# A change to a kernel

A Trainium2 kernel in Tile. Each change is traced through the code before it is run; then its result is given, and at the end why.

## The inputs

From the reference program:

~~~python
D_MODEL = 1024
BATCH = 1
SEQ = 2048
DEPTH = 1
DEC_BATCH = 1
DEC_SEQ = 32
PAST_LEN = 512
CHUNK = 64
WINDOW = 128
WIN_CHUNKS = WINDOW // CHUNK
BAND = (WIN_CHUNKS + 1) * CHUNK
HEAD_DIM = 64
ATTN_WIDTH = D_MODEL // 2
N_Q_HEADS = ATTN_WIDTH // HEAD_DIM
N_KV_HEADS = 2
GROUP = N_Q_HEADS // N_KV_HEADS
GLA_WIDTH = D_MODEL - ATTN_WIDTH
GLA_HEADS = 4
GLA_DV = GLA_WIDTH // GLA_HEADS
GLA_DK = GLA_DV // 2
GLA_LOWRANK = 16
GLA_TAU = 16.0
D_FF = 4 * D_MODEL
EPS = 1e-6
IN_SIZES = (N_Q_HEADS * HEAD_DIM,
            N_KV_HEADS * HEAD_DIM,
            N_KV_HEADS * HEAD_DIM,
            GLA_HEADS * GLA_DK,
            GLA_HEADS * GLA_DK,
            GLA_HEADS * GLA_DV,
            GLA_WIDTH,
            GLA_LOWRANK)
N_IN = sum(IN_SIZES)
IN_SPLITS = [sum(IN_SIZES[:i + 1]) for i in range(len(IN_SIZES) - 1)]
kernel_name = "hybrid_swa_sink_gla_stream_step"
_drawn_inputs = setup_inputs
def setup_inputs(seed: int = 0) -> dict:
    key = jax.random.key(seed)
    ks = jax.random.split(key, 20)
    f32 = jnp.float32
    nrm = lambda k, shape, s=1.0: jax.random.normal(k, shape, f32) * s
    return {
        "x_prompt": nrm(ks[0], (BATCH, SEQ, D_MODEL)),
        "x_sample": nrm(ks[1], (DEC_BATCH, DEC_SEQ, D_MODEL)),
        "cache_k": nrm(ks[2], (DEPTH, DEC_BATCH, WINDOW, N_KV_HEADS, HEAD_DIM)),
        "cache_v": nrm(ks[3], (DEPTH, DEC_BATCH, WINDOW, N_KV_HEADS, HEAD_DIM)),
        "state_gla": nrm(ks[4], (DEPTH, DEC_BATCH, GLA_HEADS, GLA_DK, GLA_DV)),
        "g_mix": 1.0 + nrm(ks[5], (DEPTH, D_MODEL), 0.02),
        "w_in": nrm(ks[6], (DEPTH, D_MODEL, N_IN), D_MODEL ** -0.5),
        "w_alpha": nrm(ks[7], (DEPTH, GLA_LOWRANK, GLA_HEADS * GLA_DK), GLA_LOWRANK ** -0.5),
        "b_alpha": nrm(ks[8], (DEPTH, GLA_HEADS * GLA_DK), 0.1),
        "g_q": 1.0 + nrm(ks[9], (DEPTH, HEAD_DIM), 0.02),
        "g_k": 1.0 + nrm(ks[10], (DEPTH, HEAD_DIM), 0.02),
        "sinks": nrm(ks[11], (DEPTH, N_Q_HEADS), 0.5),
        "g_gla_out": 1.0 + nrm(ks[12], (DEPTH, GLA_DV), 0.02),
        "w_out": nrm(ks[13], (DEPTH, D_MODEL, D_MODEL), D_MODEL ** -0.5),
        "g_ffn": 1.0 + nrm(ks[14], (DEPTH, D_MODEL), 0.02),
        "w_up": nrm(ks[15], (DEPTH, D_MODEL, D_FF), D_MODEL ** -0.5),
        "w_down": nrm(ks[16], (DEPTH, D_FF, D_MODEL), D_FF ** -0.5),
    }
def setup_inputs(seed=0):
    import zlib
    import numpy as np
    out = dict(_drawn_inputs(seed))
    spreads = {}
    factors = {'g_q': 199.083, 'sinks': 200.0, 'g_gla_out': 60.176, 'g_ffn': 9.937}
    for name, (base, spread) in spreads.items():
        noise = np.random.default_rng([zlib.crc32(name.encode()), seed]).standard_normal(out[name].shape)
        drawn = base * np.exp(spread * noise) if base else spread * noise
        out[name] = __import__('jax').numpy.asarray(drawn.astype(out[name].dtype))
    for name, factor in factors.items():
        out[name] = (out[name] * factor).astype(out[name].dtype)
    return out
~~~

## The kernel

This version passes the check below. Parts that the changes do not touch are left out, as marked.

~~~python
from contextlib import ExitStack
import numpy as np
import concourse.bass as bass
import concourse.tile as tile
from concourse import mybir
from concourse._compat import with_exitstack
F32 = mybir.dt.float32
F32R = mybir.dt.float32r
I32 = mybir.dt.int32
AF = mybir.ActivationFunctionType
ALU = mybir.AluOpType
AX = mybir.AxisListType
PSUM = bass.MemoryType.PSUM
DRAM = bass.MemoryType.DRAM
NOSYNC = mybir.DependencyInfo(mybir.DependencyClass.NoSync, mybir.DependencyReason.DATA)
P = 128
D = 1024
KB = D // P
NT = 16
NS = 32
EPS = 1e-6
LEVELS = (64, 32, 16, 8, 4, 2, 1)
class Builder:
    def __init__(self, ctx, tc, a, o, nt=NT, ffn=True):
# ... lines 25 to 27 left out
        self.V, self.S, self.G, self.T, self.Q = nc.vector, nc.scalar, nc.gpsimd, nc.tensor, nc.sync
        pool = lambda name, bufs, **kw: ctx.enter_context(tc.tile_pool(name=name, bufs=bufs, **kw))
        self.const = pool("const", 1)
        self.small = pool("small", 3)
        self.io = pool("io", 5)
        self.w = pool("w", 8)
        self.dram = pool("dram", 1, space=DRAM)
        self.psm = pool("psm", 3, space=PSUM)
        self.pss = pool("pss", 5, space=PSUM)
        tiles = list(range(nt)) + [nt]
        dt = lambda shape, name: self.dram.tile(shape, F32, tag=name, name=name)
        self.mixT = [dt([P, KB, self.rows(t)], f"mixT{t}") for t in tiles]
        self.nTd = [[dt([P, KB, self.rows(t)], f"nT{x}{t}") for x in "hl"] for t in tiles]
        self.cad = [dt([16, self.rows(t)], f"ca{t}") for t in tiles]
        self.rsd = [dt([self.rows(t), 1], f"rs{t}") for t in tiles]
        self.rgd = [dt([self.rows(t), 512], f"rgd{t}") for t in tiles]
        self.last_pe = self.last_table = None
        self.clock = 0.0
        self.state_clock = -1e9
        self.tasks = []
        self.seq = 0
    def rows(self, t):
        return NS if t == self.nt else P
    def x_src(self, t):
        return self.a["x_sample"] if t == self.nt else self.a["x_prompt"][t * P : (t + 1) * P, :]
    def io_tile(self, name):
        return self.io.tile([P, D], F32, tag="io", name=name)
    def w_tile(self, name):
        return self.w.tile([P, 2048], F32R, tag="w", name=name)
    def tok_pair(self, name, n):
        return tuple(
            self.tok.tile([P, KB * 320], F32R, tag="tok", name=f"{name}{x}")[:, : KB * n].rearrange(
                "p (k t) -> p k t", k=KB
            )
            for x in "hl"
        )
    def ps_m(self, name):
        return self.psm.tile([P, 512], F32, tag="mm", name=name)
    def ps_s(self, name):
        return self.pss.tile([P, 512], F32, tag="s2", name=name)
    def _pe(self, ins, ns):
        if self.last_pe is not None:
            self.tc.add_manual_dep(ins.ins, self.last_pe.ins.name, NOSYNC, reason="program order")
        self.last_pe = ins
        self.clock += ns
    def mm(self, out, lhsT, rhs, start, stop):
        n = 1
        for d in rhs.shape[1:]:
            n *= d
        m = 1
        for d in lhsT.shape[1:]:
            m *= d
        if rhs.dtype == F32R:
            ns = max(n / 2.4 + 2.5, 0.835 * m)
        else:
            ns = 4 * n / 2.4 + 5
            if m <= 64:
                ns /= 2
        self._pe(self.T.matmul(out, lhsT, rhs, start=start, stop=stop), ns)
    def tr(self, out, in_):
        r = in_.shape[0]
        self._pe(self.T.transpose(out=out, in_=in_, identity=self.ident[:r, :r]), 109)
    def table(self, *args, **kw):
        ins = self.S.activation(*args, **kw)
        if self.last_table is not None:
            self.tc.add_manual_dep(ins.ins, self.last_table.ins.name, NOSYNC, reason="table order")
        self.last_table = ins
    def spawn(self, gen, delay=0):
        task = [self.clock + delay, self.seq, gen]
        self.seq += 1
        self.tasks.append(task)
        return task
    def _resume(self, task):
        try:
            task[0] = self.clock + next(task[2])
        except StopIteration:
            task[2] = None
            self.tasks.remove(task)
    def tick(self):
        while True:
            due = [t for t in self.tasks if t[0] <= self.clock]
            if not due:
                return
            self._resume(min(due, key=lambda t: (t[0], t[1])))
    def finish(self, *tasks):
        tasks = tasks or list(self.tasks)
        while any(t[2] is not None for t in tasks):
            t = min((t for t in self.tasks if any(t is x for x in tasks)), key=lambda t: (t[0], t[1]))
            self.clock = max(self.clock, t[0])
            self._resume(t)
    def mm3(self, ps, lh, ll, rh, rl, first, last):
        self.mm(ps, lh, rh, first, False)
        self.mm(ps, lh, rl, False, False)
        self.mm(ps, ll, rh, False, last)
    def gemm(self, ps, lh, ll, rh, rl):
        for kb in range(KB):
            self.mm3(ps, lh(kb), ll(kb), rh(kb), rl(kb), kb == 0, kb == KB - 1)
            if kb % 2 or ps.shape[1] > 300:
                self.tick()
    def gemm_wide(self, ps, xh, xl, w):
        self.gemm(ps, xh, xl, lambda kb: w[kb // 4][0][:, kb % 4, :], lambda kb: w[kb // 4][1][:, kb % 4, :])
    def rsqrt(self, ms, r, n, name, y=None, q=None):
        V = self.V
        if y is None:
            y = self.small.tile([P, 16], F32, tag="rsq_y", name=f"rsq_y_{name}")[:r, :n]
            q = self.small.tile([P, 16], F32, tag="rsq_q", name=f"rsq_q_{name}")[:r, :n]
        yi = y.bitcast(I32)
        V.tensor_scalar(out=yi, in0=ms.bitcast(I32), scalar1=1, scalar2=None, op0=ALU.logical_shift_right)
        V.tensor_scalar(out=yi, in0=yi, scalar1=-1, scalar2=0x5F3759DF, op0=ALU.mult, op1=ALU.add)
        for _ in range(3):
# ... lines 138 to 141 left out
    def rms(self, xt, sq, r, name):
        ss = self.small.tile([P, 1], F32, tag="ss", name=f"ss_{name}")[:r]
        self.S.activation(sq[:r], xt[:r], AF.Square, accum_out=ss)
        self.V.tensor_scalar(out=ss, in0=ss, scalar1=1.0 / D, scalar2=EPS, op0=ALU.mult, op1=ALU.add)
        return self.rsqrt(ss, r, 1, name)
    def split_weight(self, src, hi, lo, hi_eng="act", lo_eng="pool", parts=1):
        k, c = src.shape[1], src.shape[2]
        tile_ = self.io_tile("stage")[:, : k * c].rearrange("p (k c) -> p k c", k=k)
        for i in range(parts):
# ... lines 151 to 158 left out
            eng.tensor_tensor(out=lo[:, ks], in0=raw, in1=hi[:, ks].bitcast(F32), op=ALU.subtract)
    def cols_pair(self, w, c0, name, engs=(("act", "pool"), ("act", "pool")), k0=0, nk=KB):
        n = 2048 // nk
        h, l = (self.w_tile(f"{name}{x}").rearrange("p (k c) -> p k c", k=nk) for x in "hl")
        for i in range(2):
            ks = slice(i * nk // 2, (i + 1) * nk // 2)
            self.split_weight(w[:, k0 + ks.start : k0 + ks.stop, c0 : c0 + n], h[:, ks, :], l[:, ks, :], *engs[i])
        return h, l
    def wide_pairs(self, w, c0, name, engs=(("act", "pool"), ("act", "pool")), parts=range(2)):
        return [self.cols_pair(w, c0, f"{name}{j}", engs, 4 * j, 4) for j in parts]
    def rows_pair(self, w, k0, name, engs=(("act", "pool"), ("act", "pool"))):
        h, l = self.w_tile(f"{name}h"), self.w_tile(f"{name}l")
        h, l = (x.rearrange("p (k c) -> p k c", k=2) for x in (h, l))
        for i in range(2):
            self.split_weight(w[:, k0 + i : k0 + i + 1, :], h[:, i : i + 1], l[:, i : i + 1], *engs[i])
        return h, l
    def attention_phase(self):
        tc, a, V, S, G, Q = self.tc, self.a, self.V, self.S, self.G, self.Q
        nt = self.nt
        w_in = a["w_in"].rearrange("(k p) n -> p k n", p=P)
        with ExitStack() as ctx:
            wx = ctx.enter_context(tc.tile_pool(name="wx1a", bufs=1))
            wk = ctx.enter_context(tc.tile_pool(name="wk1a", bufs=2))
            c = ctx.enter_context(tc.tile_pool(name="c1a", bufs=1))
            nT, st = {}, {}
            def load_x(t):
                r = self.rows(t)
                x = self.io_tile(f"x1a_{t}")[:r]
                Q.dma_start(x, self.x_src(t))
                return x
            def load_xT(t):
                xT = self.io_tile(f"xT1a_{t}")[:, : KB * self.rows(t)].rearrange("p (k t) -> p k t", k=KB)
                Q.dma_start(xT, a["xT_sample"] if t == nt else a["xT_prompt"][t])
                return xT
            def front(t, xT=None):
                r = self.rows(t)
                xT = xT or load_xT(t)
                if t == nt:
                    nT[t] = (*(c.tile([P, KB, NS], F32R, tag=f"nTs{x}", name=f"nTs{x}") for x in "hl"), 0)
# ... lines 198 to 213 left out
            def scales(t, x=None):
                r = self.rows(t)
                x = x or load_x(t)
                V.tensor_copy(self.rstd[:r, t : t + 1], self.rms(x, x, r, f"a{t}"))
            def store(t):
                r = self.rows(t)
                h, l, off = nT[t]
                Q.dma_start(self.rsd[t], self.rstd[:r, t : t + 1])
                for x, dst in zip((h, l), self.nTd[t]):
                    Q.dma_start(dst, x[:, :, off : off + r].bitcast(F32))
# ... lines 224 to 235 left out
            wkv = [wx.tile([P, KB, 272], F32R, tag=f"wkv{x}", name=f"wkv{x}") for x in "hl"]
# ... lines 237 to 246 left out
            gk = c.tile([P, P], F32, tag="gk", name="gk")
            with tc.issue_after(self.weights_in):
                Q.dma_start(gk, a["g_k"])
            nsnk = c.tile([P, 4], F32, tag="nsnk", name="nsnk")
            nsnks = c.tile([P, 2], F32, tag="nsnks", name="nsnks")
            V.tensor_scalar(out=nsnk, in0=snk, scalar1=-1.0, scalar2=None, op0=ALU.mult)
            V.tensor_scalar(out=nsnks, in0=snks, scalar1=-1.0, scalar2=None, op0=ALU.mult)
            def token_gemm(ps, t, w):
                h, l, off = nT[t]
                ts = slice(off, off + self.rows(t))
                self.gemm_wide(ps, lambda kb: h[:, kb, ts], lambda kb: l[:, kb, ts], w)
            def project_q(t):
                r = self.rows(t)
                rs = self.rstd[:r, t : t + 1]
                qk = wk.tile([P, 5, 2, 64], F32, tag="qk", name=f"qk_{t}", bufs=3)
                sq = self.io_tile(f"sq_{t}")[:, :640].rearrange("p (j v d) -> p j v d", j=5, v=2)
                ps = self.ps_m(f"zq_{t}")[:r]
                token_gemm(ps, t, wq)
                pv = ps.rearrange("p (v j d) -> p j v d", v=2, j=4)
                S.activation(qk[:r, 0:4], pv, AF.Copy, scale=rs)
                S.activation(sq[:r, 0:4], pv, AF.Square, scale=rs)
                return qk, sq
            def project_kv(t, qk, sq):
# ... lines 270 to 276 left out
                v = wk.tile([P, P], F32, tag="v", name=f"v_{t}", bufs=4)
                S.activation(v[:r], ps[:, P:256], AF.Copy, scale=rs)
                ca = self.small.tile([P, 16], F32, tag="ca", name=f"ca_{t}")
                V.tensor_scalar(out=ca[:r], in0=ps[:, 256:272], scalar1=rs, scalar2=None, op0=ALU.mult)
                ss = self.small.tile([P, 10], F32, tag="ssqk", name=f"ssqk_{t}")[:r]
# ... lines 282 to 286 left out
                kn = wk.tile([P, P], F32, tag="kn", name=f"kn_{t}")
# ... lines 288 to 297 left out
            def project_gate(t):
                r = self.rows(t)
                rg = self.io_tile(f"rg_{t}")[:r, :512]
                ps = self.ps_m(f"zr_{t}")[:r]
                token_gemm(ps, t, wr)
                V.tensor_scalar(out=rg, in0=ps, scalar1=self.rstd[:r, t : t + 1], scalar2=None, op0=ALU.mult)
                Q.dma_start(self.rgd[t], rg)
            def softmax_tail(rsum, negm, snk_b, n, name):
                es = self.small.tile([P, 8], F32, tag="es", name=f"es_{name}")[:, :n]
                V.tensor_tensor(out=es, in0=negm, in1=snk_b, op=ALU.add)
                S.activation(es, es, AF.Exp)
                V.tensor_tensor(out=es, in0=es, in1=rsum, op=ALU.add)
                V.reciprocal(es, es)
                return es
            def transposed_qk(t, qk, kn, ca):
                r = self.rows(t)
                pt = self.ps_s(f"qTp_{t}").rearrange("p (j t) -> p j t", j=4)[:, :, :r]
                for j in range(4):
                    self.tr(pt[:, j], qk[:r, j].rearrange("p v d -> p (v d)"))
                pk = self.ps_s(f"kTp_{t}")
                self.tr(pk[:, :r], kn[:r])
                self.tr(pk[:16, P : P + r], ca[:r])
                caT = wk.tile([16, P], F32, tag="caT", name=f"caT_{t}", bufs=1)
                V.tensor_copy(caT[:, :r], pk[:16, P : P + r])
                Q.dma_start(self.cad[t], caT[:, :r])
                return pt, pk[:, :r]
            def attend_sample(qk, kn, v, ca):
                ck = wk.tile([P, P], F32, tag="ck", name="ck", bufs=1)
                cv = wk.tile([P, P], F32, tag="cv", name="cv", bufs=1)
# ... lines 327 to 331 left out
                qT = wk.tile([P, 4, NS], F32, tag="qTs", name="qTs", bufs=1)
                V.tensor_scalar(out=qT, in0=pt, scalar1=gq, scalar2=None, op0=ALU.mult)
                W = P + NS
                kS = wk.tile([P, W], F32, tag="kS", name="kS", bufs=1)
# ... lines 336 to 340 left out
                Pt = wk.tile([P, 2, W], F32, tag="Ps", name="P_s", bufs=1)
                negm = self.small.tile([P, 2], F32, tag="negm_s", name="negm_s", bufs=1)
                rsum = self.small.tile([P, 2], F32, tag="rsum_s", name="rsum_s", bufs=1)
                mx = self.small.tile([P, 2], F32, tag="mx_s", name="mx_s", bufs=1)
# ... lines 345 to 362 left out
                pB = wk.tile([P, 256], F32, tag="pB", name="pB_s")
                pA = wk.tile([P, 512], F32, tag="pA", name="pA_s")
# ... lines 365 to 372 left out
                aT = self.mid.tile([P, 4, P], F32, tag="mo", name="aT_s", bufs=2)
                S.activation(aT[:, :, :NS], o[:, :, :NS], AF.Copy)
                Q.dma_start(self.mixT[nt][:, 0:4, :], aT[:, :, :NS])
            def attend(t, qk, kn, v, ca):
                yield 8500
                pt, pk = transposed_qk(t, qk, kn, ca)
                qT = wk.tile([P, 2, 4, 64], F32, tag="qT", name=f"qT_{t}")
# ... lines 380 to 388 left out
                kW = wk.tile([P, 2 * P], F32, tag="kW", name=f"kW_{t}", bufs=3)
# ... lines 390 to 394 left out
                negm = self.small.tile([P, 2, 4], F32, tag="negm", name=f"negm_{t}")
                rsum = self.small.tile([P, 2, 4], F32, tag="rsum", name=f"rsum_{t}")
                mx = self.small.tile([P, 2, 4], F32, tag="mx", name=f"mx_{t}")
                Pc, Pbs, parts = [], [], []
                for ch in range(2):
# ... lines 400 to 409 left out
                    Pt = wk.tile([P, 4, 192], F32, tag="P", name=f"P_{t}_{ch}", bufs=4)
# ... lines 411 to 433 left out
                    Pb = wk.tile([P, 2, 2, 64], F32, tag="Pb", name=f"Pb_{t}_{ch}", bufs=4)
# ... lines 435 to 444 left out
                for ch in range(2):
                    ops = []
                    for vt, a0, m in parts[ch]:
                        pp = self.ps_s(f"pT_{t}_{ch}_{m}")
                        if m == P:
                            for u in range(4):
                                self.tr(pp[:, u * P : (u + 1) * P], Pc[ch][:, u, a0 : a0 + m])
                            pT = wk.tile([P, 512], F32, tag="pA", name=f"pS_{t}_{ch}_{m}")
                        else:
                            for jp in range(2):
                                self.tr(pp[:, jp * P : (jp + 1) * P], Pbs[ch][:, jp].rearrange("p v k -> p (v k)"))
                            pT = wk.tile([P, 256], F32, tag="pB", name=f"pS_{t}_{ch}_{m}")
# ... lines 457 to 468 left out
                aT = self.mid.tile([P, 4, P], F32, tag="mo", name=f"aT_{t}", bufs=2)
                S.activation(aT, o, AF.Copy)
                Q.dma_start(self.mixT[t][:, 0:4, :], aT)
            VB = [c.tile([P, 2, P], F32, tag=f"VB{i}", name=f"VB{i}") for i in range(4)]
# ... lines 473 to 509 left out
    GLA_ENG = (("act", "pool"), ("dve", "dve"))
    def load_gla_consts(self):
        a, c, Q, V = self.a, self.mid, self.Q, self.V
        ct = lambda shape, name, dt=F32: c.tile(shape, dt, tag=name, name=name, bufs=1)
        masks, d0 = ct([P, 7, 32], "masks", I32), ct([P, 288], "d0")
        wal, bal = ct([16, 256], "wal"), self.bal
        one, ones = ct([P, 1], "one"), ct([P, 2], "ones")
# ... lines 517 to 525 left out
    def prepare_gla(self, part):
        w_in = self.a["w_in"].rearrange("(k p) n -> p k n", p=P)
        if part == 0:
            self.wqg = self.cols_pair(w_in, 768, "wqg", self.GLA_ENG)
            self.wkg = self.cols_pair(w_in, 1024, "wkg", self.GLA_ENG)
            self.wvg = self.wide_pairs(w_in, 1280, "wvg", self.GLA_ENG, (0,))
        else:
            self.wvg += self.wide_pairs(w_in, 1280, "wvg", self.GLA_ENG, (1,))
    def gla_tokens(self, h, tiles):
        pair = self.tok_pair(f"nTb_{h}", 288)
        rb = self.mid.tile([P, 288], F32, tag="rb", name=f"rb_{h}")
        off = 0
        for t in tiles:
            r = self.rows(t)
            for x, src in zip(pair, self.nTd[t]):
                self.Q.dma_start(x[:, :, off : off + r].bitcast(F32), src)
            self.Q.dma_start(rb[:, off : off + r], self.rsd[t].rearrange("r o -> o r").broadcast_to([P, r]))
            off += r
        return pair, off, rb
    def gla_cols(self, wt, p, name, rh, rl, N):
        ps = self.ps_m(name)[:, :N]
        cols = slice(p * P, (p + 1) * P)
        self.gemm(ps, lambda kb: wt[0][:, kb, cols], lambda kb: wt[1][:, kb, cols], rh, rl)
        return ps
    def decay(self, h, tail=None):
        V, S, Q = self.V, self.S, self.Q
        _, d0, wal, bal, one, _ = self.gla_consts
        tiles = self.halves[h]
        N = sum(self.rows(t) for t in tiles)
        resets = d0 if h == 0 else d0[:, NS:]
        tmp = self.io_tile(f"la_{h}")
        la, ca = tmp[:, :576].rearrange("p (q t) -> p q t", q=2), tmp[:16, 576:864]
        off = 0
        for t in tiles:
            Q.dma_start(ca[:, off : off + self.rows(t)], self.cad[t])
            off += self.rows(t)
        yield 5000 + 4000 * (h == 0)
        cc = self.cc[h] = self.mid.tile([P, 2, 288], F32, tag="cc", name=f"cc_{h}")
        for p in range(2):
            ps = self.ps_s(f"la_{h}_{p}")[:, :N]
            self.mm(ps, wal[:, p * P : (p + 1) * P], ca[:, :N], True, True)
            S.activation(la[:, p, :N], ps, AF.Abs, bias=bal[:, p : p + 1])
            V.tensor_scalar(out=cc[:, p, :N], in0=ps, scalar1=bal[:, p : p + 1], scalar2=0.0, op0=ALU.add, op1=ALU.min)
        self.table(la[:, :, :N], la[:, :, :N], AF.Exp, scale=-1.0)
        self.table(la[:, :, :N], la[:, :, :N], AF.Ln, bias=one)
        if tail:
            tail(h)
        V.tensor_tensor(out=la[:, :, :N], in0=cc[:, :, :N], in1=la[:, :, :N], op=ALU.subtract)
        for p in range(2):
            V.tensor_tensor_scan(
                out=cc[:, p, :N], data0=resets, data1=la[:, p, :N], initial=0.0, op0=ALU.mult, op1=ALU.add
            )
    def gla_phase(self):
        tc, a, V, S, G, Q = self.tc, self.a, self.V, self.S, self.G, self.Q
        nt = self.nt
        with ExitStack() as ctx:
            wk = ctx.enter_context(tc.tile_pool(name="wk1b", bufs=2))
            c = ctx.enter_context(tc.tile_pool(name="c1b", bufs=1))
            masks, d0, wal, bal, one, ones = self.gla_consts
            ggla = c.tile([P, P], F32, tag="ggla", name="ggla")
            Q.dma_start(ggla, a["g_gla"])
            St = {}
            for key in ("p", "s"):
                St[key] = c.tile([P, 2, P], F32, tag=f"S{key}", name=f"S{key}")
            G.memset(St["p"], 0.0)
            ATs = [c.tile([P, 4, P], F32, tag=f"AT{i}", name=f"AT{i}") for i in range(2)]
# ... lines 592 to 598 left out
            def reach(n, s):
                while n >= 0 and stage[n] < s:
                    self.clock = max(self.clock, glas[n][0])
                    self._resume(glas[n])
            def gates(h):
                for t in halves[h]:
                    r = self.rows(t)
                    reach(len(gs) - 5, 4)
                    g = gs[t] = wk.tile([P, 512], F32, tag="g", name=f"g_{t}", bufs=5)
                    Q.dma_start(g[:r], self.rgd[t])
                    self.table(g[:r], g[:r], AF.Silu)
                    gv = g[:r].rearrange("p (h v) -> p h v", h=4)
                    G.tensor_tensor(out=gv, in0=gv, in1=ggla[:r].unsqueeze(1).broadcast_to([r, 4, P]), op=ALU.mult)
            def project(h):
# ... lines 613 to 615 left out
                kq = wk.tile([P, 4 * 288], F32, tag="kq", name=f"kq_{h}")
# ... lines 617 to 633 left out
                for i, t in enumerate(tiles):
# ... lines 635 to 656 left out
                    if i == len(tiles) - 2 and h + 1 < len(halves):
                        decs[h + 1] = self.spawn(self.decay(h + 1, gates), 1500)
            def after(n, s):
                for _ in range(60):
                    if n < 0 or stage[n] >= s:
                        return
                    yield 500
                reach(n, s)
            def halves_of(kq, L, m):
                a = kq[:, 0, 0]
                return bass.AP(a.tensor, a.offset, [a.ap[0], [2 * m, L // m], [2 * L + m, 2], [1, m]])
            def gla_tile(n, t, off, kq, cc):
                stage[n] = 0
                L = self.rows(t)
# ... lines 671 to 676 left out
                NL = len(lv)
                first = key == "p" and t == 0
                qk = wk.tile([P, 2, P], F32, tag="qkp", name=f"qkp_{t}")
                (G if 0 else V).tensor_tensor(out=qk[:, :, :L], in0=q, in1=k, op=ALU.mult)
                ec = wk.tile([P, 2, P], F32, tag="ec", name=f"ec_{t}", bufs=3)
                self.table(ec[:, :, :L], cv, AF.Exp, scale=1.0 / 16)
                if not first:
                    Qc = wk.tile([P, 2, P], F32, tag="Qc", name=f"Qc_{t}", bufs=3)
                    (G if 0 else V).tensor_tensor(out=Qc[:, :, :L], in0=q, in1=ec[:, :, :L], op=ALU.mult)
                Es = []
                for gi, g_ in enumerate([list(range(0, 4)), list(range(4, NL + 1))]):
                    E = wk.tile([P, 4, 2 * P], F32, tag="E", name=f"E_{t}_{gi}", bufs=4)
                    E = E[:, :, : 2 * L].rearrange("q s (p t) -> q s p t", p=2)
# ... lines 690 to 703 left out
                    for s_, li in enumerate(g_):
                        ev = E[:, s_]
                        if li == NL:
                            V.tensor_tensor(out=ev, in0=ev, in1=k, op=ALU.mult)
                            continue
                        m = lv[li]
                        e4 = ev.rearrange("q p (n h m) -> q (p n) h m", h=2, m=m)
                        V.tensor_tensor(out=e4, in0=e4, in1=halves_of(kq, L, m), op=ALU.mult)
                    Es.append(E)
                yield 9000
                yield from after(n - 2, 3)
                AT = ATs[n % 2]
                ps = self.ps_s(f"dk_{t}")
                dg = ps[:L, 256:260]
                for p in range(2):
                    for t0 in range(0, L, 64):
                        r = slice(t0, min(t0 + 64, L))
                        self.mm(dg[r, 2 * p : 2 * p + 2], qk[:, p, r], ones, True, True)
                V.copy_predicated(
                    AT[:L, :, :L], self.ident[:L, :L].bitcast(I32).unsqueeze(1).broadcast_to([L, 4, L]),
                    dg.unsqueeze(2).broadcast_to([L, 4, L]),
                )
                stage[n] = 1
                yield 4000
                def K(li):
                    return Es[0][:, li] if li < 4 else Es[1][:, li - 4]
                kd = K(NL)
                for p in range(2):
                    self.tr(ps[:L, p * P : (p + 1) * P], kd[:, p])
                kdT = wk.tile([P, 256], F32, tag="kdT", name=f"kdT_{t}")
                S.activation(kdT[:L], ps[:L, :256], AF.Copy)
                nh = max(1, L // 64)
                pa = [self.ps_s(f"A{hh}_{t}") for hh in range(2)]
                at, c0 = {}, 0
                for li, m in enumerate(lv):
                    w = 64 if m == 64 else L // nh // 2
                    at[li] = [x[:, c0 : c0 + 2 * w].rearrange("s (p x) -> s p x", p=2) for x in pa]
                    c0 += 2 * w
                    for p in range(2):
                        for a0 in range(nh if m < 64 else 1):
                            s0, s1 = (slice(0, 64), slice(64, P)) if m == 64 else (slice(a0 * 64, a0 * 64 + L // nh),) * 2
                            for hh in range(2):
                                x = K(li)[hh * 64 : hh * 64 + 64, p]
                                q2 = x[:, s1]
                                if m < 64:
                                    q2 = q2.rearrange("q (n h m) -> q n h m", h=2, m=m)[:, :, 1, :]
                                self.mm(at[li][hh][s0, p], x[:, s0], q2, True, True)
                    if li == 2:
                        yield 300
                A4 = AT.rearrange("s (p h) t -> s p h t", p=2)
                for li, m in enumerate(lv):
                    for hh in range(2):
                        src = at[li][hh]
                        if m == 64:
                            S.activation(A4[:64, :, hh, 64:], src[:64], AF.Copy)
                            continue
                        for a0 in range(nh):
                            r = slice(a0 * 64, a0 * 64 + L // nh)
                            if m == 32:
                                r1, r2 = slice(r.start, r.start + 32), slice(r.start + 32, r.stop)
                                S.activation(A4[r1, :, hh, r2], src[r1], AF.Copy)
                                continue
                            w = src.shape[2]
                            dst = A4[r, :, hh, r].rearrange("s p (n h m) -> s p n h m", h=2, m=m)[:, :, :, 1, :]
                            mk = masks[r, LEVELS.index(m), :w].rearrange("s (n m) -> s n m", m=m)
                            V.copy_predicated(
                                dst, mk.unsqueeze(1).broadcast_to([L // nh, 2, w // m, m]),
                                src[r].rearrange("s p (n m) -> s p n m", m=m),
                            )
                stage[n] = 2
                yield 10000 if t != nt - 1 else 5000
                yield from after(n - 1, 3)
                yield from after(n - 2, 4)
                while t not in vready:
                    yield 500
                v, sq, g = vs[t][:, :512], vs[t][:, 512:], gs[t]
                while self.clock < self.state_clock + 2500:
                    yield self.state_clock + 2500 - self.clock
                ps = [self.ps_s(f"go{hh}_{t}") for hh in range(2)]
                o = [x[:L, :256].rearrange("t (p v) -> t p v", p=2) for x in ps]
                for p in range(2):
                    if not first:
                        for hh in range(2):
                            hp = slice(hh * 64, hh * 64 + 64)
                            self.mm(o[hh][:, p], Qc[hp, p, :L], St_[hp, p], True, False)
                    for hh in range(2):
                        hd = 2 * p + hh
                        self.mm(o[hh][:, p], AT[:L, hd, :L], v[:L, hd * P : (hd + 1) * P], first, True)
                ds = ps[1][:, 256:].rearrange("k (p v) -> k p v", p=2)
                for p in range(2):
                    for hh in range(2):
                        k0, v0 = p * P + hh * 64, (2 * p + hh) * P
                        self.mm(ds[hh * 64 : hh * 64 + 64, p], kdT[:L, k0 : k0 + 64], v[:L, v0 : v0 + P], True, True)
                if key == "p":
                    self.state_clock = self.clock
                for p in range(2):
                    V.scalar_tensor_tensor(
                        out=St_[:, p], in0=St_[:, p], scalar=ec[:, p, L - 1 : L], in1=ds[:, p], op0=ALU.mult, op1=ALU.add
                    )
                ss = self.small.tile([P, 4], F32, tag="ssg", name=f"ssg_{t}")[:L]
                for hh in range(2):
                    S.activation(sq[:L, hh * 256 : hh * 256 + 256].rearrange("t (p v) -> t p v", p=2), o[hh], AF.Square)
                V.reduce_sum(ss, sq[:L].rearrange("t (h v) -> t h v", h=4), axis=AX.X)
                V.tensor_scalar(out=ss, in0=ss, scalar1=1.0 / P, scalar2=EPS, op0=ALU.mult, op1=ALU.add)
# ... lines 808 to 818 left out
                gT = self.mid.tile([P, 4, P], F32, tag="mo", name=f"gT_{t}", bufs=2)
# ... lines 820 to 829 left out
            for key, name in (("p", "s_prompt"), ("s", "s_sample")):
                for p in range(2):
                    for hh in range(2):
                        Q.dma_start(self.o[name][2 * p + hh], St[key][hh * 64 : hh * 64 + 64, p, :])
    def load_wout(self, pi, halves=range(2), engs=(("act", "pool"), ("act", "pool"))):
        w_out = self.a["w_out"].rearrange("(k p) n -> p k n", p=P)
        return [self.wide_pairs(w_out, 512 * fh, f"wo{pi}_{fh}", engs) for fh in halves]
# ... lines 837 to 849 left out
    def project_out(self, f, N, rhs, wo, name):
        ps = (self.ps_s if f % 2 else self.ps_m)(f"op{name}_{f}")[:, :N]
        cs = slice(f % 4 * P, (f % 4 + 1) * P)
        w = lambda kb, x: wo[f // 4][kb // 4][x][:, kb % 4, cs]
        self.gemm(ps, lambda kb: w(kb, 0), lambda kb: w(kb, 1), lambda kb: rhs(kb, 0), lambda kb: rhs(kb, 1))
        return ps
    def prepare_ffn(self, part):
# ... lines 857 to 861 left out
        N = self.size(self.pieces[0][0])
# ... lines 863 to 876 left out
    def size(g):
        return sum(t1 - t0 for _, t0, t1 in g)
    def ffn_phase(self, pieces):
        tc, a, V, S, G, Q = self.tc, self.a, self.V, self.S, self.G, self.Q
        nt = self.nt
        NM = max(self.size(g) for p in pieces for g in p)
        H = KB // 2
        with ExitStack() as ctx:
            late = ctx.enter_context(tc.tile_pool(name="late2", bufs=1))
            wk = ctx.enter_context(tc.tile_pool(name="wk2", bufs=1))
            w_up = a["w_up"].rearrange("(k p) n -> p k n", p=P)
            w_dn = a["w_down"].rearrange("(k p) n -> p k n", p=P)
            NF = a["w_up"].shape[1] // 256
            wo = self.wo
            mem = lambda pool, n, name, dt=F32R: pool.tile([P, n], dt, tag=name, name=name)
# ... lines 892 to 900 left out
            def load_y(pi, gi):
                N = self.size(pieces[pi][gi])
                yt = ymem[gi][:, : KB * N].rearrange("p (k t) -> p k t", k=KB)
                off = 0
                for t, t0, t1 in pieces[pi][gi]:
                    src = (a["xT_sample"] if t == nt else a["xT_prompt"][t])[:, :, t0:t1]
                    self.y_loads = Q.dma_start(yt[:, :, off : off + t1 - t0], src).ins
                    off += t1 - t0
                return yt
            def next_mix(pi, gi):
                n = self.size(pieces[pi][gi])
                names = (("T2", "T4"), ("T3", "B22"))[gi]
                hi, lo = ([view(tok[x][y], n) for x in names] for y in range(2))
                self.load_mix(pieces[pi][gi], hi, lo)
                mix[gi] = lambda kb, x: (hi, lo)[x][kb // H][:, kb % H, :]
            def token_sums(name, N, accs):
                n = next(n for n in range(1, N) if N % n == 0 and N // n <= P)
                r = N // n
                ps = self.ps_s(f"ss_{name}")[:r, : 2 * n]
                for c in range(2 * n):
                    acc = accs[c // n][:, c % n * r : (c % n + 1) * r]
                    self.mm(ps[:, c : c + 1], acc, self.ones, True, True)
                ms = self.small.tile([P, 8], F32, tag="msy", name=f"msy_{name}", bufs=1)[:r, : 2 * n]
                V.tensor_scalar(out=ms, in0=ps, scalar1=1.0 / D, scalar2=EPS, op0=ALU.mult, op1=ALU.add)
                return self.rsqrt(ms, r, 2 * n, f"y{name}")
            def token_scale(name, N, rs, gi):
                r, n = rs.shape[0], rs.shape[1] // 2
                rb = self.ps_s(f"rb_{name}_{gi}")[:, :N]
                for c in range(n):
                    x = rs[:, gi * n + c : gi * n + c + 1].broadcast_to([r, P])
                    self.mm(rb[:, c * r : (c + 1) * r], x, self.ident[:r, :r], True, True)
                S.activation(cb[gi], rb, AF.Copy)
            def up_weights(b, name):
# ... lines 934 to 938 left out
                A = lambda m, k: raw[k - 1][:, :, (m - 1) * P : m * P]
                ts = [self.w_tile(f"{name}_{i}").rearrange("p (i x k c) -> p i x k c", i=2, x=2, k=H) for i in range(4)]
                names = ("A11", "A12", "S1", "S2", "S4", "S3", "A22")
                ws = dict(zip(names, ((t[:, i, 0], t[:, i, 1]) for t in ts for i in range(2))))
                def pair(x, src):
                    h, l = ws[x]
                    S.activation(h, src, AF.Copy)
                    G.tensor_tensor(out=l, in0=src, in1=f32(h), op=ALU.subtract)
# ... lines 947 to 963 left out
            for pi, groups in enumerate(pieces):
                N = self.size(groups[0])
                T = {x: [view(m, N) for m in tok[x]] for x in tok}
# ... lines 967 to 969 left out
                ws = {}
                def pair(x, k, src, scale=1.0):
                    h, l = (m[:, k, :] for m in T[x])
                    S.activation(h, src, AF.Copy, scale=scale)
                    if isinstance(scale, float):
                        V.tensor_tensor(out=l, in0=src, in1=f32(h), op=ALU.subtract)
                    else:
                        V.scalar_tensor_tensor(out=l, in0=src, scalar=scale, in1=f32(h), op0=ALU.mult, op1=ALU.subtract)
                def residual(gi, f, ps):
                    yf = y[gi][:, f, :]
                    V.tensor_tensor(out=ps, in0=ps, in1=yf, op=ALU.add)
                    S.activation(yf, ps, AF.Copy)
                    return yf
                def square(gi, f, sq):
                    acc, yf = sums[gi], y[gi][:, f, :]
                    S.activation(sq if f else acc, yf, AF.Square)
                    if f:
                        V.tensor_tensor(out=acc, in0=acc, in1=sq, op=ALU.add)
                def diff(k, out, in0, tmp):
                    S.activation(tmp, y[1][:, k, :], AF.Copy, scale=g(k))
                    V.scalar_tensor_tensor(out=out, in0=in0, scalar=g(H + k), in1=tmp, op0=ALU.mult, op1=ALU.subtract)
                def fused(x, scale, ps, op):
                    V.scalar_tensor_tensor(out=ps, in0=x, scalar=scale, in1=ps, op0=ALU.mult, op1=op)
                def first_group(f, ps):
                    residual(0, f, ps)
                    pair(("B11", "B21")[f // H], f % H, ps, g(f))
                    square(0, f, ps)
# ... lines 997 to 1027 left out
                def product(b, w, t):
                    ps = (self.ps_m if w in ("A11", "S4", "A22") else self.ps_s)(f"P{w}{t}_{pi}_{b}")[:, :N]
                    wh, wl = ws[b][0][w]
                    th, tl = T[t]
                    for kb in range(H):
                        self.mm3(ps, wh[:, kb], wl[:, kb], th[:, kb], tl[:, kb], kb == 0, kb == H - 1)
                        self.tick()
                    return ps
                tt = lambda out, x, y, op=ALU.add: V.tensor_tensor(out=out, in0=x, in1=y, op=op)
                r0, r1, r2 = r
                def finished(i, ps, x):
                    tt(ps, ps, x)
                    V.scalar_tensor_tensor(out=ps, in0=ps, scalar=0.0, in1=cb[i // 2], op0=ALU.max, op1=ALU.mult)
                    S.activation(ps, ps, AF.Square)
                    S.activation(uh[i], ps, AF.Copy)
                    tt(ul[i], ps, f32(uh[i]), ALU.subtract)
                def up_head(b):
                    S.activation(r0, product(b, "A11", "B11"), AF.Copy)
                    p2 = product(b, "A12", "B21")
                    if b:
                        finished(0, p2, r0)
                    return p2
# ... lines 1050 to 1062 left out
                def up_rest(b, p2):
                    if b == 0:
                        return up_first(p2)
                    tt(r2, product(b, "S2", "T2"), r0)
                    tt(r1, product(b, "S3", "T3"), r2)
                    finished(1, product(b, "A22", "T4"), r1)
                    p5 = product(b, "S1", "T1")
                    tt(r2, p5, r2)
                    finished(3, p5, r1)
                    finished(2, product(b, "S4", "B22"), r2)
                def down(b, gi, first=0):
                    yg, (dnh, dnl) = y[gi], ws[b][1]
                    pss = {}
# ... lines 1076 to 1122 left out
    def build(self):
        a, nt = self.a, self.nt
        self.packed = self.const.tile([P, 153], F32, tag="packed", name="packed")
        self.rstd = self.const.tile([P, nt + 1], F32, tag="rstd", name="rstd")
        self.ones = self.const.tile([P, 1], F32, tag="ones1", name="ones1")
        cuts = np.cumsum([0, P, 1, 4, 2, 2, 8, 8])
        self.g0 = int(cuts[5])
        self.ident, self.gq, self.snk, self.snks, self.bal, self.gmix, self.gffn = (
            self.packed[:, int(i) : int(j)] for i, j in zip(cuts, cuts[1:])
        )
        self.pieces, at = [], 0
        for n in (320, 360, 360):
            piece = []
            for gi in range(2):
                end = at + n - (NS if at == 0 else 0)
                g = [(t, max(at - t * P, 0), min(end - t * P, P)) for t in range(at // P, -(-end // P))]
                piece.append(g + ([(nt, 0, NS)] if at == 0 else []))
                at = end
            self.pieces.append(piece)
        self.cc, self.mix = {}, []
        with self.tc.tile_pool(name="tok1", bufs=4) as self.tok, self.tc.tile_pool(name="mid1", bufs=2) as self.mid:
            self.attention_phase()
            self.gla_phase()
        if self.with_ffn:
            self.ffn_phase(self.pieces)
@with_exitstack
def hybrid_kernel(ctx: ExitStack, tc: tile.TileContext, a, o, nt=NT, ffn=True):
    Builder(ctx, tc, a, o, nt, ffn).build()
def _arrays(inputs):
    A = {k: np.asarray(v) for k, v in inputs.items()}
    T = A["x_prompt"].shape[1]
# ... lines 1154 to 1170 left out
    out["g_k"] = wide(np.tile(A["g_k"].reshape(64), 2))
    out["g_gla"] = wide(A["g_gla_out"].reshape(P))
    sinks = A["sinks"].reshape(8)
    out["packed"] = np.concatenate(
        [
            np.eye(P, dtype=np.float32),
            np.tile(A["g_q"].reshape(64), 2)[:, None],
# ... lines 1178 to 1186 left out
    masks = np.zeros((P, 7, 32), np.int32)
# ... lines 1188 to 1195 left out
_OUTS = {
# ... lines 1197 to 1205 left out
_SHAPES = {
# ... lines 1207 to 1215 left out
def _results(outs):
    return tuple(np.ascontiguousarray(outs[n].T if n[:2] == "yT" else outs[n]).reshape(_SHAPES[n]) for n in _OUTS)
def kernel(**inputs):
# ... lines 1219 to 1222 left out
    for name, arr in _arrays(inputs).items():
        arrays[f"in_{name}"] = arr
        a[name] = nc.dram_tensor(f"in_{name}", arr.shape, mybir.dt.from_np(arr.dtype), kind="ExternalInput").ap()
    for name, shape in _OUTS.items():
        o[name] = nc.dram_tensor(f"out_{name}", shape, F32, kind="ExternalOutput").ap()
# ... lines 1228 to 1232 left out
~~~

## The check

Each version is built for the chip and then run in the instruction-level simulator with its race detector on. The run must end, and the outputs must be finite and agree with the reference within bounds. A version can fail by a data race, a semaphore race, a deadlock, NaN or inf, wrong values, a read of memory that it has not written, or a refusal by the build. The simulator fills memory that was never written with NaN and refuses most reads of bytes that still belong to an earlier tile. Tile gives a tile its slot at its first write; tiles of one tag take their slots in the order in which the code first writes them, while other ready work may be reordered; a deadlock over slots is found when the kernel is built. The race detector takes semaphore waits and drains, with what follows from them, as order. Queue order serves between TensorE's matmuls and transposes, except in the row-tile case below; on another engine it does not order a compute instruction's write after an earlier compute instruction's read, whatever the distance. It also counts as data races, when nothing orders them, two engines on one PSUM bank and 32-partition quadrant, reads included; two matmuls from different row tiles of one tiling mode into one bank and quadrant; and two Pool instructions in which different Q7 cores both read or both write the same 16 partitions, the cores being counted from each operand's start partition. A wait on an engine's compute instruction covers its earlier compute instructions. Most reads of SBUF or PSUM bytes last written under another tensor's name are refused, padding included.

## Change 1, to the kernel above

~~~diff
--- before.py
+++ after.py
@@ -33,7 +33,7 @@
         self.w = pool("w", 8)
         self.dram = pool("dram", 1, space=DRAM)
         self.psm = pool("psm", 3, space=PSUM)
-        self.pss = pool("pss", 5, space=PSUM)
+        self.hold = self.gap = 0.0
         tiles = list(range(nt)) + [nt]
         dt = lambda shape, name: self.dram.tile(shape, F32, tag=name, name=name)
         self.mixT = [dt([P, KB, self.rows(t)], f"mixT{t}") for t in tiles]
@@ -104,11 +104,13 @@
             task[2] = None
             self.tasks.remove(task)
     def tick(self):
-        while True:
+        while self.clock >= self.hold:
             due = [t for t in self.tasks if t[0] <= self.clock]
             if not due:
                 return
             self._resume(min(due, key=lambda t: (t[0], t[1])))
+            if self.gap:
+                self.hold = self.clock + self.gap
     def finish(self, *tasks):
         tasks = tasks or list(self.tasks)
         while any(t[2] is not None for t in tasks):
@@ -561,16 +563,23 @@
             off += self.rows(t)
         yield 5000 + 4000 * (h == 0)
         cc = self.cc[h] = self.mid.tile([P, 2, 288], F32, tag="cc", name=f"cc_{h}")
+        if N <= 2 * P:
+            x = self.ps_s(f"la_{h}")
+            ps = [x[:, p * N : (p + 1) * N] for p in range(2)]
+        else:
+            ps = [self.ps_s(f"la_{h}_{p}")[:, :N] for p in range(2)]
         for p in range(2):
-            ps = self.ps_s(f"la_{h}_{p}")[:, :N]
-            self.mm(ps, wal[:, p * P : (p + 1) * P], ca[:, :N], True, True)
-            S.activation(la[:, p, :N], ps, AF.Abs, bias=bal[:, p : p + 1])
-            V.tensor_scalar(out=cc[:, p, :N], in0=ps, scalar1=bal[:, p : p + 1], scalar2=0.0, op0=ALU.add, op1=ALU.min)
+            self.mm(ps[p], wal[:, p * P : (p + 1) * P], ca[:, :N], True, True)
+        for p in range(2):
+            S.activation(cc[:, p, :N], ps[p], AF.Identity, bias=bal[:, p : p + 1])
+        S.activation(la[:, :, :N], cc[:, :, :N], AF.Abs)
         self.table(la[:, :, :N], la[:, :, :N], AF.Exp, scale=-1.0)
         self.table(la[:, :, :N], la[:, :, :N], AF.Ln, bias=one)
         if tail:
             tail(h)
-        V.tensor_tensor(out=la[:, :, :N], in0=cc[:, :, :N], in1=la[:, :, :N], op=ALU.subtract)
+        V.scalar_tensor_tensor(
+            out=la[:, :, :N], in0=cc[:, :, :N], scalar=0.0, in1=la[:, :, :N], op0=ALU.min, op1=ALU.subtract
+        )
         for p in range(2):
             V.tensor_tensor_scan(
                 out=cc[:, p, :N], data0=resets, data1=la[:, p, :N], initial=0.0, op0=ALU.mult, op1=ALU.add
@@ -718,7 +727,7 @@
                 for p in range(2):
                     for t0 in range(0, L, 64):
                         r = slice(t0, min(t0 + 64, L))
-                        self.mm(dg[r, 2 * p : 2 * p + 2], qk[:, p, r], ones, True, True)
+                        self.mm(dg[r, p : p + 3 : 2], qk[:, p, r], ones, True, True)
                 V.copy_predicated(
                     AT[:L, :, :L], self.ident[:L, :L].bitcast(I32).unsqueeze(1).broadcast_to([L, 4, L]),
                     dg.unsqueeze(2).broadcast_to([L, 4, L]),
@@ -733,12 +742,12 @@
                 kdT = wk.tile([P, 256], F32, tag="kdT", name=f"kdT_{t}")
                 S.activation(kdT[:L], ps[:L, :256], AF.Copy)
                 nh = max(1, L // 64)
-                pa = [self.ps_s(f"A{hh}_{t}") for hh in range(2)]
-                at, c0 = {}, 0
+                pa = self.psa.tile([P, 4, 256], F32, tag="A", name=f"A_{t}")
+                cols, c0 = [], 0
                 for li, m in enumerate(lv):
                     w = 64 if m == 64 else L // nh // 2
-                    at[li] = [x[:, c0 : c0 + 2 * w].rearrange("s (p x) -> s p x", p=2) for x in pa]
-                    c0 += 2 * w
+                    cols.append(slice(c0, c0 + w))
+                    c0 += w
                     for p in range(2):
                         for a0 in range(nh if m < 64 else 1):
                             s0, s1 = (slice(0, 64), slice(64, P)) if m == 64 else (slice(a0 * 64, a0 * 64 + L // nh),) * 2
@@ -747,29 +756,27 @@
                                 q2 = x[:, s1]
                                 if m < 64:
                                     q2 = q2.rearrange("q (n h m) -> q n h m", h=2, m=m)[:, :, 1, :]
-                                self.mm(at[li][hh][s0, p], x[:, s0], q2, True, True)
-                    if li == 2:
+                                self.mm(pa[s0, 2 * hh + p, cols[li]], x[:, s0], q2, True, True)
+                    if li in (1, 3):
                         yield 300
-                A4 = AT.rearrange("s (p h) t -> s p h t", p=2)
                 for li, m in enumerate(lv):
-                    for hh in range(2):
-                        src = at[li][hh]
-                        if m == 64:
-                            S.activation(A4[:64, :, hh, 64:], src[:64], AF.Copy)
+                    src = pa[:, :, cols[li]]
+                    if m == 64:
+                        V.tensor_copy(AT[:64, :, 64:], src[:64])
+                        continue
+                    for a0 in range(nh):
+                        r = slice(a0 * 64, a0 * 64 + L // nh)
+                        if m == 32:
+                            r1, r2 = slice(r.start, r.start + 32), slice(r.start + 32, r.stop)
+                            V.tensor_copy(AT[r1, :, r2], src[r1])
                             continue
-                        for a0 in range(nh):
-                            r = slice(a0 * 64, a0 * 64 + L // nh)
-                            if m == 32:
-                                r1, r2 = slice(r.start, r.start + 32), slice(r.start + 32, r.stop)
-                                S.activation(A4[r1, :, hh, r2], src[r1], AF.Copy)
-                                continue
-                            w = src.shape[2]
-                            dst = A4[r, :, hh, r].rearrange("s p (n h m) -> s p n h m", h=2, m=m)[:, :, :, 1, :]
-                            mk = masks[r, LEVELS.index(m), :w].rearrange("s (n m) -> s n m", m=m)
-                            V.copy_predicated(
-                                dst, mk.unsqueeze(1).broadcast_to([L // nh, 2, w // m, m]),
-                                src[r].rearrange("s p (n m) -> s p n m", m=m),
-                            )
+                        w = src.shape[2]
+                        dst = AT[r, :, r].rearrange("s j (n h m) -> s j n h m", h=2, m=m)[:, :, :, 1, :]
+                        mk = masks[r, LEVELS.index(m), :w].rearrange("s (n m) -> s n m", m=m)
+                        V.copy_predicated(
+                            dst, mk.unsqueeze(1).broadcast_to([L // nh, 4, w // m, m]),
+                            src[r].rearrange("s j (n m) -> s j n m", m=m),
+                        )
                 stage[n] = 2
                 yield 10000 if t != nt - 1 else 5000
                 yield from after(n - 1, 3)
@@ -788,7 +795,7 @@
                             self.mm(o[hh][:, p], Qc[hp, p, :L], St_[hp, p], True, False)
                     for hh in range(2):
                         hd = 2 * p + hh
-                        self.mm(o[hh][:, p], AT[:L, hd, :L], v[:L, hd * P : (hd + 1) * P], first, True)
+                        self.mm(o[hh][:, p], AT[:L, 2 * hh + p, :L], v[:L, hd * P : (hd + 1) * P], first, True)
                 ds = ps[1][:, 256:].rearrange("k (p v) -> k p v", p=2)
                 for p in range(2):
                     for hh in range(2):
@@ -1141,10 +1148,16 @@
             self.pieces.append(piece)
         self.cc, self.mix = {}, []
         with self.tc.tile_pool(name="tok1", bufs=4) as self.tok, self.tc.tile_pool(name="mid1", bufs=2) as self.mid:
-            self.attention_phase()
-            self.gla_phase()
+            with self.tc.tile_pool(name="pss", bufs=5, space=PSUM) as self.pss:
+                self.attention_phase()
+            with self.tc.tile_pool(name="psa", bufs=1, space=PSUM) as self.psa:
+                with self.tc.tile_pool(name="pssg", bufs=3, space=PSUM) as self.pss:
+                    self.gap = 700
+                    self.gla_phase()
+                    self.gap = 0
         if self.with_ffn:
-            self.ffn_phase(self.pieces)
+            with self.tc.tile_pool(name="pss2", bufs=5, space=PSUM) as self.pss:
+                self.ffn_phase(self.pieces)
 @with_exitstack
 def hybrid_kernel(ctx: ExitStack, tc: tile.TileContext, a, o, nt=NT, ffn=True):
     Builder(ctx, tc, a, o, nt, ffn).build()
~~~

### Trace

1. Hunks in order.
- `__init__`: kernel-wide `pss` (5 banks) removed; `hold`, `gap` added.
- `tick`: resumes tasks only once `clock >= hold`; emission order only.
- `decay`: for N ≤ 256 both halves share one `s2` tile; ScalarE writes `cc` = ps + bal, `la` = |cc|; the min moves into a `scalar_tensor_tensor`.
- `dg` matmul: output columns `p : p + 3 : 2` instead of `2p : 2p+2`.
- `pa`: one `psa` tile [P, 4, 256] fp32, two banks, index `2*hh + p`; yields at li 1 and 3.
- Evacuation: four heads per instruction, ScalarE copies become VectorE copies.
- `o` matmul reads `AT[:L, 2*hh + p]`.
- `build`: `pss` (5), `psa` (1) with `pssg` (3), `pss2` (5), one scope per phase; `gap = 700` in the GLA phase.

2. PSUM space. Attention: psm 3 + pss 5 = 8 banks. GLA: psm 3 + psa 4·256·4 B = 4096 B = 2 banks + pssg 3 = 8. FFN: 3 + 5 = 8. Each phase fits exactly. `decay(0)` and `prepare_ffn` may be started from lines that are left out; `ps_s` looks up `self.pss` when it is called, so a tile comes from the pool open at that moment. Whether one is carried over a scope edge cannot be seen.

3. `decay` values. Before: cc = min(z+b, 0), la = ln(1 + exp(−|z+b|)), result cc − la. After: cc = z+b, la the same, and `op0=ALU.min` with scalar 0.0, then subtract `la`, gives min(cc, 0) − la. The scan then overwrites `cc`. `resets` is 288 wide for h = 0 and 256 otherwise, so h = 0 takes the two-tile branch and N = 256 fills columns 0..255 and 256..511 of one bank. Does the second `start=True` spoil the first half? The Trainium skill, PSUM — Partial Sum Buffer, states that the flag clears written-bits over the bank and not data; nothing accumulates here, so both halves survive. Both matmuls contract 16 partitions from partition 0, the same row tile. Only ScalarE reads the bank, after both writes. Abs and Identity need no manual ordering against the table calls for correctness.

4. Head order. The printed `ones` is a [P, 2] tile filled in lines left out; the old output put its column hh at head 2p+hh. Now p = 0 writes `dg` columns 0, 2 (slice 0:3:2) and p = 1 writes 1, 3 (slice 1:4:2), so column = 2·hh + p. All four are written. `pa[s0, 2*hh + p]`, the copies into `AT[:, :, ...]` and the read `AT[:L, 2*hh + p]` use that same index, while `v` keeps `hd = 2p + hh`. The heads pair up correctly. The stride-2 output is fp32, so each element is an aligned 4-byte word, and with start and stop both set each element is overwritten.

5. Columns of `pa`. L = 128: w = 64, then 128//2//2 = 32 six times: 0:64, 64:96, …, 224:256, total 256. Sample, L = 32: nh = 1, w = 16 per level, well inside. No output crosses a bank, as each lies in one 1 KiB row. Indices 0, 1 (hh = 0) are bank 0 and 2, 3 (hh = 1) bank 1, so operands from partitions 0..63 and 64..127 land in different banks. That closes the row-tile question inside a level.

6. Reads of `pa`. m = 64 wrote rows 0..63 and `src[:64]` reads those. m = 32 wrote rows 0..63 and 64..127 and reads r1 = 0..31 and 64..95. The predicated copies read `src[r]`, written for both a0. All readers are on VectorE, with one PSUM input each, and come after every matmul of the tile. Is the access pattern too deep? `dst` is s, j, n, m: partition plus three free dims, as before with p in place of j. For the copy `AT[64:96, :, 96:128]` from `src[64:96]`, partitions match. No unwritten byte is read.

7. One slot for tag "A". Can tile n+1 write `pa` between the yields of tile n? Tile n first writes `pa`, yields 300 twice, then evacuates. `tick` picks the minimum due time, and with `gap` only one resume happens per 700. If tile n+1 reaches its `pa` matmuls during such a yield, they would need the slot that tile n still holds, while `_pe` chains them in front of the remaining matmuls of tile n: a cycle. Tile n+1 reaches `pa` 9000 + 4000 after its spawn, as does tile n. The spawns of a half's first two tiles have one tile's v projection between them, a `gemm_wide` of 24 matmuls at about 216 each, so they are roughly 5200 apart. Tile n needs three resumes, about 3·700 plus its own matmul time, and its due time stays below that of tile n+1 while the spacing exceeds a few hundred plus delays. `after(n - 2, 3)` can hold tile n back and shrink the spacing; tile n+1 is held likewise by n−1, which follows n−2. `reach` resumes one generator through to a stage, which could drive a later tile only for `len(gs) - 5`, an older one. The spawn lines are left out, so the margin is estimated, not proven.

8. Three slots for tag "s2". Users include `dk` (1), `go` (2), `la` (1 where `N <= 2 * P`, else 2), and a probable transpose tile in the tail, left out. `dk_t` is first written at stage 1 and held across `yield 4000` until `kdT` is copied. Is a fourth live tile possible? `go0`, `go1` of tile n−1 plus `dk` of tile n make three. A deadlock comes if a new tile's first write precedes, in the TensorE chain, for every slot a matmul on which the release of that slot depends. A held `dk` blocks one slot until its later transposes. `go` tiles have all matmuls emitted in one resume, and `sq` is read out at once; if the tail keeps `o` across a yield, its last readers are non-TensorE work, though they sit in in-order queues that Tile arranges itself. Two `dk` held (tiles n, n+1 less than 4000 apart) plus a `go` pair, whose matmuls alternate hh = 0, 1 and need both slots, would make four. With spacing near 5200 against a hold of 4000 plus gap delays, two open `dk` windows are possible but need a `go` resume inside their overlap. Before the change the peak was `dk` or an A pair plus `go`, within 5; the A pair has left the tag and `la` shrank to one tile.

9. `hold` after the phase: `gap = 0` leaves `hold` at most 700 ahead, and `finish` ignores it, so tasks still end.

10. Weighing. Values, head order, banks and written ranges close on printed lines. No fault is certain. The remaining risks are a slot cycle on "s2" or "A", and a tile crossing a pool scope, both resting on unseen spawn timing. The riskiest new access is the two-bank `pa` write from two row tiles, closed by `pa[s0, 2 * hh + p, cols[li]]`. The forecast is a pass, with deadlock at build next.

Verdict before the run: it passes the check (chance of passing: 62 in 100).

### Result

The version deadlocked.

~~~text
DeadlockException: Deadlock detected!
Tile rb_5_6220 (needed by I-6223, InstDMACopy from kernel.py::544) is waiting for a slot of tag 'rb' of pool 'mid1' (bufs=2); all of that tag's slots are held by rb_3_5236, rb_4_5735.
Tile nTb_5h_6218 (needed by I-6221, InstDMACopy from kernel.py::543) is waiting for a slot of tag 'tok' of pool 'tok1' (bufs=4); all of that tag's slots are held by nTb_3h_5234, nTb_3l_5235, nTb_4h_5733, nTb_4l_5734.
Tile g_8_6244 (needed by I-6245, InstDMACopy from kernel.py::617) is waiting for a slot of tag 'g' of pool 'wk1b' (bufs=5); all of that tag's slots are held by g_3_4811, g_4_5286, g_5_5298, g_6_5835, g_7_5847.
Tile E_6_0_6092 (needed by I-6093, InstTensorTensor from kernel.py::709) is waiting for a slot of tag 'E' of pool 'wk1b' (bufs=4); all of that tag's slots are held by E_4_0_5550, E_4_1_5561, E_5_0_5629, E_5_1_5640.
Tile A_5_5901 (needed by I-5902, InstMatmult from kernel.py::86) is waiting for a slot of tag 'A' of pool 'psa' (bufs=1); all of that tag's slots are held by A_4_5870.
If the tiles on a line above must be live at the same time, raise bufs= for their tag or give some of them another tag.
  line 1241, in kernel: with tile.TileContext(nc, schedule_with_timeline_sim=True) as tc:
~~~

## Trying a fix

Step 7 found this cycle: A_5's first matmul (I-5902) wants tag 'A', bufs=1, while A_4 holds it with matmuls or copies still unissued. The repair must order tile n+1's `pa` after tile n's stage 2; waiting just before `pa` keeps the two-bank tile and both yields.

~~~diff
--- before.py
+++ after.py
@@ -743,4 +743,5 @@
                 S.activation(kdT[:L], ps[:L, :256], AF.Copy)
                 nh = max(1, L // 64)
+                yield from after(n - 1, 2)
                 pa = self.psa.tile([P, 4, 256], F32, tag="A", name=f"A_{t}")
                 cols, c0 = [], 0
~~~

`stage[n] = 2` follows every matmul and copy of `pa`, so the next tile's first matmul no longer precedes any of them in the `_pe` chain. The wait comes after the `kdT` copy, so it holds no `dk` slot. Its 500 polls take turns under `gap = 700` and delay later tiles, which may expose a cycle on the three 's2' slots or on 'E'; the stage waits limit the open `dk` tiles. A pass is more likely than not. Chance of passing: 69 in 100.

The patched version passed the check.

The run confirms that `yield from after(n - 1, 2)` cures the fault for the check, with five `s2` slots still cut to three; it was not run on a chip. It gives up the interleaving of two tiles' `pa` work, which one slot forbids anyway. It does not show how near 's2' or 'E' came to a cycle. The forecast's limit on open `dk` tiles rests partly on left-out lines, where stage 3 is likely set.

## Why change 1 failed

With tag 'A' at one slot, a tile must have its last matmul into `pa` emitted before the next tile's first matmul into its own `pa` enters the `_pe` chain, and no later use of `pa` may wait on anything behind that matmul. A full tile needs 4 + 6·8 = 52 matmuls, and the generator hands control away after 12 and after 28 of them. In the message, `A_4_5870` and `A_5_5901` leave only the 30 numbers 5871 to 5900 between them, too few for the 52 matmuls of tile 4, so tile 5 did start its `pa` while tile 4 was unfinished.

The earlier kernel also yielded there, at `li == 2`, but drew its pair from five `s2` slots with no `gap`, which likely protected it.

On a chip. The build stops while the instructions are being ordered, so no program exists and nothing reaches a chip.

The trace in hindsight. Step 7 described the exact cycle, then set it aside: "its due time stays below that of tile n+1 while the spacing exceeds a few hundred plus delays". The spacing of about 5200 was assumed to last until the `pa` matmuls, which the printed code does not guarantee. `_resume` resets the due time to `self.clock + next(task[2])`, so after `yield 300` tile n ranks behind any task that was already overdue when it was resumed. The new `hold` keeps `tick` from resuming another task until 700 after its last resume, which likely makes overdue tasks common. Of the printed guards, `after(n - 2, 3)` comes before `pa` but concerns the tile before last; `after(n - 1, 3)` and `after(n - 2, 4)` come only after it.

Step 10 forecast a pass on a margin that step 7 called "estimated, not proven". Step 8's risk, three `s2` slots, is not in the message, and the patched version keeps `pssg` at 3.

Two smaller claims were too strong. Step 7 ties the driving of another tile by `reach` to `len(gs) - 5`, but the printed `after` ends in `reach(n, s)` too, again for an older tile. Step 8 says that `la` shrank to one tile, which holds only where `N <= 2 * P`; step 3 had found that h = 0 still takes two.

To carry over. When a change puts a tile in a one-slot tag and the generator yields between its first write and its last use, with TensorE instructions chained in emission order, look for something that keeps the next generator's first write behind every chained instruction on which the release of the held tile depends. An estimated clock spacing does not close the question.
